# A change to a kernel

A Trainium2 kernel in raw Bass. Each change is traced through the code before it is run; then its result is given, and at the end why.

## The inputs

From the reference program:

~~~python
D_MODEL = 1024
BATCH = 1
SEQ = 128
DEPTH = 1
DEC_BATCH = 1
DEC_SEQ = 256
PAST_LEN = 128
GRID_W = 64
ATTN_HEADS = 8
KV_HEADS = 2
HEAD_DIM = 64
ATTN_WIDTH = ATTN_HEADS * HEAD_DIM
KV_WIDTH = KV_HEADS * HEAD_DIM
ROPE_THETA = 10000.0
Q_BLOCK = 128
GLA_HEADS = 4
GLA_DK = 64
GLA_DV = 128
GLA_K_WIDTH = GLA_HEADS * GLA_DK
GLA_V_WIDTH = GLA_HEADS * GLA_DV
GLA_GATE_RANK = 16
GLA_TAU = 16.0
GLA_CHUNK = 64
N_BRANCHES = 2
IN_WIDTHS = (ATTN_WIDTH, KV_WIDTH, KV_WIDTH, GLA_K_WIDTH, GLA_K_WIDTH, GLA_V_WIDTH, GLA_V_WIDTH,
             2 * GLA_GATE_RANK, N_BRANCHES * D_MODEL)
IN_TOTAL = (ATTN_WIDTH + 2 * KV_WIDTH + 2 * GLA_K_WIDTH + 2 * GLA_V_WIDTH
            + 2 * GLA_GATE_RANK + N_BRANCHES * D_MODEL)
N_GROUPS = 4
EXPERTS_PER_GROUP = 8
N_EXPERTS = N_GROUPS * EXPERTS_PER_GROUP
D_EXPERT = 256
TOP_K_INNER = 2
DEEPNORM_ALPHA = (2.0 * DEPTH) ** 0.25
DEEPNORM_BETA = (8.0 * DEPTH) ** -0.25
LN_EPS = 1e-6
RMS_EPS = 1e-6
~~~

The reference program's inputs, by name, type and shape:

~~~text
x_prompt: float32 [1, 128, 1024]
x_sample: float32 [1, 256, 1024]
cache_k: float32 [1, 1, 128, 2, 64]
cache_v: float32 [1, 1, 128, 2, 64]
state_gla_fwd: float32 [1, 1, 4, 64, 128]
state_gla_bwd: float32 [1, 1, 4, 64, 128]
c: float32 [1, 1024]
c_ctx: float32 [1024]
w_ada: float32 [1, 1024, 6144]
b_ada: float32 [1, 6144]
w_in: float32 [1, 1024, 4384]
q_norm: float32 [1, 64]
k_norm: float32 [1, 64]
gla_w_gate: float32 [1, 2, 16, 256]
gla_b_gate: float32 [1, 2, 256]
gla_norm: float32 [1, 128]
w_br_attn: float32 [1, 512, 1024]
w_br_gla: float32 [1, 512, 1024]
w_out: float32 [1, 1024, 1024]
ln1_g: float32 [1, 1024]
ln1_b: float32 [1, 1024]
router_group_w: float32 [1, 1024, 4]
router_group_b: float32 [1, 4]
router_expert_w: float32 [1, 1024, 32]
router_expert_b: float32 [1, 32]
exp_w_gate: float32 [1, 32, 1024, 256]
exp_w_up: float32 [1, 32, 1024, 256]
exp_w_down: float32 [1, 32, 256, 1024]
ln2_g: float32 [1, 1024]
ln2_b: float32 [1, 1024]
~~~

## The kernel

This version passes the check below. Parts that the changes do not touch are left out, as marked.

~~~python
import numpy as np
from contextlib import ExitStack
import concourse.bass as bass
from concourse import mybir
fp32 = mybir.dt.float32
u32 = mybir.dt.uint32
ALU = mybir.AluOpType
ACT = mybir.ActivationFunctionType
AX = mybir.AxisListType
P = 128
D = 1024
KT = D // P
N_LAT, N_CTX, N_PAST = 256, 128, 128
LAT_TILES, TILES = N_LAT // P, (N_LAT + N_CTX) // P
CTX = TILES - 1
TOKENS = TILES * P
HALF = 512
HEADS, KV, HD = 8, 2, 64
GH, DK, DV = 4, 64, 128
PAIRS = GH // 2
CHUNK = 64
RANK = 16
GROUPS, EPG, NE, DE = 4, 8, 32, 256
TOPK = 2
SLOT_ROWS = 64
ROUNDS = TOKENS // SLOT_ROWS
ALPHA = 2.0 ** 0.25
EPS = 1e-6
TAU = 16.0
BIG = 1.0e30
IN_WIDTHS = (HEADS * HD, KV * HD, KV * HD, GH * DK, GH * DK, GH * DV, GH * DV, 2 * RANK, 2 * D)
OFF = [0]
for _w in IN_WIDTHS:
    OFF.append(OFF[-1] + _w)
KVL = 2 * KV * HD + 2 * RANK
CONSTS = dict(ident=P, incl_f=P, incl_b=P, excl_f=P, excl_b=P, before=P, ones=P,
              chunks=2, selcol=2, ropeC=LAT_TILES * HD, ropeS=LAT_TILES * HD,
              iota=NE, iota_rows=P, ids=TOPK * TILES * 2, unused=2 * NE, mhalf=8)
EMPTY = 4096.0
CAT = {}
# ... lines 41 to 44 left out
NCONST = _at
LAST = 2
CHECK = 28
SERIAL = 29
def constants():
    c = np.zeros((P, NCONST + TOKENS), np.float32)
    def put(name, a):
        a = np.asarray(a, np.float32).reshape(P, -1)
        c[:, CAT[name]:CAT[name] + a.shape[1]] = a
# ... lines 54 to 88 left out
WEIGHTS = ([("ada", 0)]
           + [(x, 0) for x in ("kvl", "gqk", "vg", "q", "rg")] + [("mg", n) for n in range(4)]
           + [("br", n) for n in range(2)])
MGC = 4
PROJ = [(x, n, i) for x, n in WEIGHTS if x in ("kvl", "gqk", "vg", "q", "rg") for i in range(TILES)] \
    + [("mg", n, c) for n in range(4) for c in range(MGC)]
FIRST_MG = 5 * TILES
HEAD_JOBS = [(i, h) for i in (2, 0, 1) for j in range(HEADS // KV) for h in (j, j + HEADS // KV)]
AFTER = {j: [] for j in range(len(PROJ))}
# ... lines 98 to 112 left out
LAG = 2
PAIRED = HEADS // KV
ATT_ORDER = {2: 1, 0: 2, 1: 3}
# ... lines 116 to 132 left out
SIG_JOB = FIRST_MG + 12
SIG_BULK = (slice(0, 4), slice(8, 12), slice(4, 8), slice(12, 13))
SIG_READY = [2] * 4 + [4, 5, 6, 7]
STEPS = [x for j in range(len(PROJ)) for x in AFTER[j]]
FILL_START = 6
FILL_NORM, FILL_ROUTER, FILL_RANK, FILL_GATHER = 4, 5, 2, 4
class Banks:
    def __init__(self, ring, banks, full, read, jobs, uses, known=None):
        self.at = dict(known or {})
        for n, job in enumerate(jobs):
            b = ring[n % len(ring)]
            self.at[job] = (banks[b], full[b], read[b], uses[b])
            uses[b] += 1
    def bank(self, *job):
        return self.at[job][0]
    def claim(self, pe, *job):
        bank, _, read, k = self.at[job]
        if k:
            pe.wait_ge(read, k)
        return bank
    def filled(self, ins, *job):
        ins.then_inc(self.at[job][1], 1)
    def wait_full(self, eng, *job):
        bank, full, _, k = self.at[job]
        eng.wait_ge(full, k + 1)
        return bank
    def was_read(self, ins, *job):
        ins.then_inc(self.at[job][2], 1)
    def wait_read(self, eng, *job):
        eng.wait_ge(self.at[job][2], self.at[job][3] + 1)
HALVED = ("kvl", "gqk")
def first_jobs():
    jobs = {("modc", g): 7 for g in range(2)}
    jobs.update({("xT", 0, 0): 0, ("xT", 0, 1): 1, ("xT", 1, 0): 3, ("xT", 1, 1): 0, ("xT", 2, 0): 1, ("xT", 2, 1): 3})
    jobs.update({("ada", n): 2 for n in (0, 2, 1, 3, 4)})
    for kind, ring in zip(HALVED, ((4, 5, 6), (3, 0, 1))):
        jobs.update({("proj", kind, 0, i): ring[i] for i in range(TILES)})
    return jobs
# ... lines 171 to 183 left out
        elif kind in ("lr", "z", "kT", "qT", "gT", "pT", "score", "rows"):
# ... lines 185 to 188 left out
def main_jobs():
    jobs = []
    for j, x in enumerate(PROJ):
        jobs += [("proj",) + x for _ in range(x[0] not in HALVED)] + [step for step in AFTER[j] if step[0] == "ada" and step[1] > 4]
    jobs += [("br", c, m) for c in range(KT) for m in range(2)]
    jobs += [("wo", n, i) for i in range(TILES) for n in range(2)] + [("router",)]
    return jobs
def program(nc, T):
    ctx = ExitStack()
    with ctx:
        def sb(name, shape, dt=fp32):
            return ctx.enter_context(nc.sbuf_tensor(name, shape, dt))
        def sem(name):
            return ctx.enter_context(nc.semaphore(name))
        cst = sb("cst", [P, NCONST])
        def const(name, a=0, b=None):
            return cst[:, CAT[name] + a:CAT[name] + (CONSTS[name] if b is None else b)]
# ... lines 206 to 229 left out
        W = sb("W", [P, 2, KT * HALF])
        X = sb("X", [P, 24576])
# ... lines 232 to 235 left out
        def carve(*shape):
            n = int(np.prod(shape))
            a = X[:, at[0]:at[0] + n]
            at[0] += n
            assert at[0] <= 24576
            names = [f"x{k}" for k in range(len(shape))]
            if len(shape) > 1:
                a = a.rearrange(f"p ({' '.join(names)}) -> p {' '.join(names)}",
                                **dict(zip(names[1:], shape[1:])))
            return a
# ... lines 246 to 251 left out
        E = carve(3, 2, GH * DK)
# ... lines 253 to 256 left out
        A = carve(2, GH, P)
# ... lines 258 to 284 left out
        xr = lambda i: Y2[:, i, :]
# ... lines 286 to 291 left out
        SLOTW = 3 * KT * DE
        Wflat = W[:, :, :].rearrange("p a b -> p (a b)")
        eslot = [X[:, s * SLOTW:(s + 1) * SLOTW] for s in range(3)] + [Wflat[:, 0:SLOTW]]
        NSLOT = len(eslot)
        OVER = 2
        NY = 2
        KD = KT * DE
        def views(gate, up, down0, down1):
            return ([a.rearrange("p (k n) -> p k n", k=KT) for a in (gate, up)], [down0, down1])
        ebuf = [views(a[:, 0:KD], a[:, KD:2 * KD], a[:, 2 * KD:2 * KD + D], a[:, 2 * KD + D:3 * KD]) for a in eslot]
        PARTED = NSLOT + 1
# ... lines 303 to 306 left out
        NBUF = len(ebuf)
# ... lines 308 to 310 left out
        G = y0[:, 0:NSLOT * HALF].rearrange("p (b n) -> p b n", b=NSLOT)
# ... lines 312 to 353 left out
        h2_d = nc.dram_tensor("h2_rows", [TOKENS * 2, HALF], fp32).ap()
        mod_d = nc.dram_tensor("modulation_rows", [2, 8 * HALF], fp32).ap()
        yp_d = nc.dram_tensor("pair_rows", [TOPK * TOKENS * 2, HALF], fp32).ap()
        banks = [ctx.enter_context(nc.psum_tensor(f"bank{i}", [P, HALF], fp32)) for i in range(8)]
# ... lines 358 to 365 left out
        acc = [[banks[0], banks[3]], [banks[4], banks[7]], [banks[5], banks[2]]]
        S = {n: sem(n) for n in (
            "consts_in cond_in params_in states_in zeros_set cond_exp cond_silu x_normed pow_asked "
            "pow_done dve_step small_in kprepped qk_decayed at_masked intra_done gla_full gla_read "
            "negmax_ready q_ready pv_done gout_exp att_ready p_ready gated merged_ready mg_sig ln1_in h2_ready "
            "h2_stored exp_asked exp_done ln2_in both_ready rank_ready zeros_g lexp logg_ready "
            "onehot_ready tables_full idx_ready xTe_full xTe_ready gu_full silu_ready hid_ready hT_full "
            "hT_ready y_full y_ready moe_done ctx_out out_ready out_done table_step z_ready added "
            "settled mod_stored mod_in gate2_in slots_done round_done weights_asked weights_full "
            "w_step cleared zeros_y tok_in sel_ready alpha_ready acc_full gate_in up_in ctx_added").split()}
        x_in = [sem(f"x_in{i}") for i in range(TILES)]
        xr_in = [sem(f"xr_in{i}") for i in range(TILES)]
        fin_in = [sem(f"fin_in{i}") for i in range(TILES)]
        w_in = [sem(f"w_in{j}") for j in range(2)]
        w_free = [sem(f"w_free{j}") for j in range(2)]
        early_in = {n: sem(f"early_in{n}") for n in (1, 2, 3)}
        ada_in = [sem(f"ada_in{b}") for b in range(3)]
        half_in = {kind: sem(f"half_in_{kind}") for kind in HALVED}
        h_ready = [sem(f"h_ready{g}") for g in range(2)]
        wout_in = [sem(f"wout_in{j}") for j in range(2)]
        b_in = [sem(f"b_in{j}") for j in range(4)]
        ew_in = [sem(f"ew_in{j}") for j in range(len(ebuf))]
        ed_in = [sem(f"ed_in{j}") for j in range(len(ebuf))]
        O = {n: sem(f"over_{n}") for n in (
# ... lines 390 to 393 left out
        WJ = {w: j for j, w in enumerate(WEIGHTS)}
# ... lines 395 to 398 left out
        def bias_home(n):
            if n in (2, 3):
                return (og, tg)[n - 2], b_in[n], 16
            return abias[:, n % 2, :], b_in[n % 2], 16 * (n // 2 + 1 if n < 2 else n // 2)
        def stream(i):
            return 0 if i < LAT_TILES else 1
        block = ctx.enter_context(nc.Block())
        def load_part(eng, name, g, e, s, landed):
            src = T[name][0].rearrange("e (p k) n -> p e k n", k=KT)
            eng.dma_start(ebuf[s][0][g], pick(src, e)).then_inc(landed, 16)
        def load_gate_up(eng, e, s, landed):
            for g, name in enumerate(("exp_w_gate", "exp_w_up")):
                load_part(eng, name, g, e, s, landed)
        def load_down(eng, e, s, landed):
            if s == PARTED:
                for h in range(2):
                    eng.dma_start(ebuf[s][1][h], T["exp_w_down"][0, e].rearrange("(p h) n -> h p n", h=2)[h]).then_inc(landed, 16)
                return
            both_halves = whole[s][:, 2 * KD:3 * KD].rearrange("p (h n) -> p h n", h=2)
            src = T["exp_w_down"][0].rearrange("e (p h) n -> p e h n", h=2)
            eng.dma_start(both_halves, pick(src, e)).then_inc(landed, 16)
        def down_target(n):
            return (32 if n % NBUF == PARTED else 16) * (n // NBUF + 1)
        def pick(src, e):
            a = src[:, e:e + 1] if isinstance(e, int) else src[:, bass.ds(e, 1)]
            names = "a b c d"[0:2 * (len(a.shape) - 2) - 1]
            return a.rearrange(f"p e {names} -> p (e {names.split()[0]}) {' '.join(names.split()[1:])}")
        SENT = NE - LAST
        def settle(eng):
            eng.sem_inc(S["settled"], 1)
        def overflow(eng, again):
            eng.wait_ge(S["rank_ready"], 1)
            most = eng.value_load(maxu[0:1, 0:1], min_val=0, max_val=TOKENS)
            with eng.If(most > SLOT_ROWS):
                with eng.Fori(1, ROUNDS) as r:
                    with eng.If(r * SLOT_ROWS < most):
                        again(r)
        @block.sync
        def _(sp):
            sp.dma_start(cst[:, :], T["consts"][:, 0:NCONST]).then_inc(S["consts_in"], 16)
            def small_loads():
# ... lines 440 to 456 left out
                for d, src in enumerate((T["state_gla_fwd"], T["state_gla_bwd"])):
                    for hh in range(2):
                        sp.dma_start(Sl[hh * DK:(hh + 1) * DK, d, :, hh * DV:(hh + 1) * DV],
                                      src[0, 0].rearrange("(a b) d e -> b d a e", b=2)[hh]).then_inc(S["states_in"], 16)
            wi = T["w_in"][0].rearrange("(k p) n -> p k n", p=P)
            wa = T["w_ada"][0].rearrange("(p k) n -> p k n", k=KT)
            for i in range(TILES):
                src = T["x_sample"][0, i * P:(i + 1) * P, :] if i < LAT_TILES else T["x_prompt"][0]
                sp.dma_start(x[:, i, :], src).then_inc(x_in[i], 16)
            def load_early(n):
                sp.dma_start(early[n].rearrange("p (k n) -> p k n", k=KT), wa[:, :, n * HALF:(n + 1) * HALF])\
                    .then_inc(early_in[n], 16)
            def load_half(kind, g, landed):
                buf = W[:, WJ[kind, 0] % 2, :]
                ks = slice(4 * g, 4 * g + 4)
                if kind == "kvl":
                    w = buf[:, 0:KT * KVL].rearrange("p (k n) -> p k n", k=KT)
                    sp.dma_start(w[:, ks, 0:2 * KV * HD], wi[:, ks, OFF[1]:OFF[3]]).then_inc(landed, 16)
                    sp.dma_start(w[:, ks, 2 * KV * HD:KVL], wi[:, ks, OFF[7]:OFF[8]]).then_inc(landed, 16)
                else:
                    w = buf.rearrange("p (k n) -> p k n", k=KT)
                    sp.dma_start(w[:, ks, :], wi[:, ks, OFF[3]:OFF[3] + HALF]).then_inc(landed, 16)
            for j, (kind, n) in enumerate(WEIGHTS):
                buf = W[:, j % 2, :]
# ... lines 481 to 528 left out
            load_down(sp, 4, 4, ed_in[4])
            sp.wait_ge(S["h2_stored"], 16 * TILES)
            side.wait_full(sp, "hT", TILES - 1, 1)
            load_part(sp, "exp_w_up", 1, PARTED, PARTED, ew_in[PARTED])
            def refill_down(n):
                if n >= NBUF:
                    sp.wait_ge(S["y_full"], n - NBUF + 1)
                load_down(sp, n, n % NBUF, ed_in[n % NBUF])
            for n in range(NBUF, NE):
                if n == SERIAL + 1:
                    refill_down(SERIAL)
                sp.wait_ge(S["gu_full"], n - NBUF + 1)
                if n < NE - 1:
                    load_gate_up(sp, n, n % NBUF, ew_in[n % NBUF])
                else:
                    load_part(sp, "exp_w_gate", 0, n, n % NBUF, S["gate_in"])
                    load_part(sp, "exp_w_up", 1, n, n % NBUF, S["up_in"])
                if n == NBUF:
                    sp.dma_start(tokr, T["consts"][:, NCONST:]).then_inc(S["tok_in"], 16)
                refill_down(n - 1 if n <= SERIAL else n)
            def again(r):
                sp.wait_ge(S["round_done"], r)
                settle(sp)
                with sp.Fori(0, NE) as it:
                    sp.wait_ge(O["turn"], (r - 1) * NE + it + 1)
                    settle(sp)
                    load_gate_up(sp, it, OVER, O["w_in"])
                    load_down(sp, it, OVER, O["d_in"])
            overflow(sp, again)
# ... lines 558 to 571 left out
        def _(pool):
# ... lines 573 to 579 left out
            def power(n):
                asked[0] += 1
                pool.wait_ge(S["pow_asked"], asked[0])
                nc.gpsimd.tensor_tensor(rstd[:, 0:n], ss[:, 0:n], const("mhalf", 0, n), ALU.pow)\
                    .then_inc(S["pow_done"], 1)
# ... lines 585 to 620 left out
            def gather_rows(n):
                pool.indirect_dma_start(G[:, n % NSLOT, :], None, h2_d,
                                        bass.IndirectOffsetOnAxis(ap=gidx[:, n:n + 1], axis=0),
                                        bounds_check=2 * TOKENS - 1, oob_is_err=False).then_inc(g_in[n % NSLOT], 16)
            def scatter_rows(n, landed):
                pool.indirect_dma_start(yp_d, bass.IndirectOffsetOnAxis(ap=sidx[:, n:n + 1], axis=0),
                                        Yo[:, n % NY, :], None,
                                        bounds_check=2 * TOPK * TOKENS - 1, oob_is_err=False)\
                    .then_inc(landed, 16)
# ... lines 630 to 678 left out
            nc.gpsimd.tensor_tensor(fin(CTX, 0), fin(CTX, 0), fin(CTX, 1), ALU.add).then_inc(S["ctx_added"], 1)
# ... lines 680 to 682 left out
        def _(dve):
            V = nc.vector
            steps = [0]
            told = {}
            def step(ins):
                steps[0] += 1
                ins.then_inc(S["dve_step"], 1)
                dve.wait_ge(S["dve_step"], steps[0])
            def tell(ins, name):
                told[name] = told.get(name, 0) + 1
                ins.then_inc(S[name], 1)
                dve.wait_ge(S[name], told[name])
            powers = [0]
            def ask_power(out, in_, scale, shift):
                powers[0] += 1
                V.tensor_scalar(out, in_, scale, shift, ALU.mult, ALU.add).then_inc(S["pow_asked"], 1)
            def power(out, in_, scale, shift):
                ask_power(out, in_, scale, shift)
                dve.wait_ge(S["pow_done"], powers[0])
            def norm(src, dst):
                for g in range(2):
                    step(V.bn_stats(stats[:, g, :], src[:, g * HALF:(g + 1) * HALF]))
                step(V.bn_aggr(mv[:, :], stats[:, :, :].rearrange("p a b -> p (a b)")))
                power(ss[:, 0:1], mv[:, 1:2], 1.0, EPS)
                return V.tensor_scalar(dst, src, mv[:, 0:1], rstd[:, 0:1], ALU.subtract, ALU.mult)
            def half_stats(src, g):
                return V.bn_stats(stats[:, g, :], src[:, g * HALF:(g + 1) * HALF])
# ... lines 710 to 724 left out
            def per_head(src, h):
                return src.rearrange("p (h d) -> p h d", h=h)
            def rms(src, h, w, scale, shift, gain):
                n = h * w
                step(V.tensor_tensor(t1[:, 0:n], src, src, ALU.mult))
                step(V.tensor_reduce(ss[:, 0:h], per_head(t1[:, 0:n], h), AX.X, ALU.add))
                power(ss[:, 0:h], ss[:, 0:h], scale, shift)
                step(V.tensor_tensor(per_head(src, h), per_head(src, h),
                                     rstd[:, 0:h].unsqueeze(2).to_broadcast([P, h, w]), ALU.mult))
                return V.tensor_tensor(per_head(src, h), per_head(src, h),
                                       gain.unsqueeze(1).to_broadcast([P, h, w]), ALU.mult)
            def rope(src, h, i):
                n, w4 = h * HD, HD // 4
                C = const("ropeC", i * HD, (i + 1) * HD).unsqueeze(1).to_broadcast([P, h, HD])
                sn = const("ropeS", i * HD, (i + 1) * HD).rearrange("p (a b c) -> p a b c", a=2, b=2)
                step(V.tensor_tensor(per_head(t1[:, 0:n], h), per_head(src, h), C, ALU.mult))
                v = src.rearrange("p (h a b c) -> p h a b c", h=h, a=2, b=2)
                o = t2[:, 0:n].rearrange("p (h a b c) -> p h a b c", h=h, a=2, b=2)
                for b in range(2):
                    step(V.tensor_tensor(o[:, :, :, b, :], v[:, :, :, 1 - b, :],
                                         sn[:, :, b, :].unsqueeze(1).to_broadcast([P, h, 2, w4]), ALU.mult))
                step(V.tensor_tensor(t1[:, 0:n], t1[:, 0:n], t2[:, 0:n], ALU.add))
            def modulation(n):
                bank = main.wait_full(dve, "ada", n)
                bias, landed, target = bias_home(n)
                dve.wait_ge(landed, target)
                if n == 11:
                    dve.wait_ge(S["mod_stored"], 16 * 4)
                ins = V.tensor_tensor(part[:, n % 4, :], bank[:, :], bias, ALU.add)
                main.was_read(ins, "ada", n)
# ... lines 755 to 761 left out
            def normed(i):
                dve.wait_ge(x_in[i], 16)
                tell(norm(x[:, i, :], x[:, i, :]), "x_normed")
# ... lines 765 to 788 left out
            def block_rows(hh):
                return slice(hh * DK, (hh + 1) * DK)
# ... lines 791 to 927 left out
                tell(V.tensor_tensor(mT[:, :, c, :], by_tile[0], by_tile[1], ALU.add), "merged_ready")
            for i in range(TILES):
                for n in range(2):
                    cols = slice(n * HALF, (n + 1) * HALF)
                    dve.wait_ge(S["mod_in"], 16 * 6)
                    bank = main.wait_full(dve, "wo", n, i)
                    ins = V.tensor_tensor(x1(i)[:, cols], bank[:, :], g1b[:, stream(i), cols], ALU.mult)
                    main.was_read(ins, "wo", n, i)
                    main.wait_read(dve, "wo", n, i)
                    dve.wait_ge(xr_in[i], 16)
                    step(V.scalar_tensor_tensor(x1(i)[:, cols], xr(i)[:, cols], ALPHA, x1(i)[:, cols],
                                                ALU.mult, ALU.add))
                    step(half_stats(x1(i), n))
                dve.wait_ge(S["ln1_in"], 32)
                step(norm_affine(x1(i), x1(i), ln1(0), ln1(1), have_stats=True))
                normed = PTr[:, 0:2, :].rearrange("p a n -> p (a n)")
                tell(norm_affine(x1(i), normed, sc2b[:, stream(i), :], sh2b[:, stream(i), :], halves=h2_halves(i)),
                     "h2_ready")
            bank = main.wait_full(dve, "router")
# ... lines 947 to 951 left out
            def wide(a, n):
                return a.unsqueeze(2).to_broadcast([P, TILES, n])
            def ramp(n):
                return const("iota", 0, n).unsqueeze(1).to_broadcast([P, TILES, n])
            def first_of(values, best, tmp, out, n):
                step(V.tensor_tensor(tmp, values, wide(best, n), ALU.is_equal))
                step(V.scalar_tensor_tensor(tmp, tmp, -64.0, ramp(n), ALU.mult, ALU.add))
                step(V.tensor_reduce(rv[:, 7, :], tmp, AX.X, ALU.min))
                step(V.tensor_tensor(out, tmp, wide(rv[:, 7, :], n), ALU.is_equal))
# ... lines 961 to 991 left out
            def tables(r):
# ... lines 993 to 1000 left out
                V.tensor_copy(back[:, :], banks[4][:, 0:NE]).then_inc(ready, 1)
                V.tensor_scalar(rkj, rkj, -float(SLOT_ROWS), None, ALU.add).then_inc(S["table_step"], 1)
                dve.wait_ge(S["table_step"], r + 1)
                if not isinstance(r, int):
                    row_weights(r)
            def row_weights(r):
                lat, ctx = (wl, wc) if isinstance(r, int) else (wlo, wco)
                V.tensor_scalar(ctx[:, :], banks[4][:, NE:2 * NE], 2.0 * N_LAT, None, ALU.is_ge).then_inc(S["w_step"], 1)
                dve.wait_ge(S["w_step"], 3 * r + 1)
                V.tensor_tensor(ctx[:, :], ctx[:, :], banks[4][:, 2 * NE:3 * NE], ALU.mult).then_inc(S["w_step"], 1)
                dve.wait_ge(S["w_step"], 3 * r + 2)
                V.tensor_tensor(lat[:, :], banks[4][:, 2 * NE:3 * NE], ctx[:, :], ALU.subtract).then_inc(S["w_step"], 1)
                dve.wait_ge(S["w_step"], 3 * r + 3)
            tables(0)
            step(V.tensor_copy(gf[:, :], banks[4][:, NE:2 * NE]))
# ... lines 1016 to 1029 left out
            def gate_times_up(n):
                dve.wait_ge(S["silu_ready"], n + 1)
                V.tensor_tensor(hid, sg, gub[n % 2][:, P:2 * P], ALU.mult).then_inc(S["hid_ready"], 1)
            def hidden(n):
                dve.wait_ge(S["hT_full"], n + 1)
                V.tensor_copy(hidT, banks[1][:, 0:P]).then_inc(S["hT_ready"], 1)
            def gains(n):
                if n:
                    dve.wait_ge(S["y_ready"], n)
                step(V.tensor_scalar(gw, g2r[:, 0, :], wl[:, n:n + 1], None, ALU.mult))
                step(V.scalar_tensor_tensor(gw, g2r[:, 1, :], wc[:, n:n + 1], gw, ALU.mult, ALU.add))
            def evict(n):
                dve.wait_ge(S["y_full"], n + 1)
                if n < NY:
                    dve.wait_ge(S["cleared"], 16 * LAST)
                else:
                    dve.wait_ge(scattered[n % NY], (n // NY) * 16)
                V.tensor_tensor(Yo[:, n % NY, :], banks[6][:, :], gw, ALU.mult).then_inc(S["y_ready"], 1)
            def add_pair(i):
                dve.wait_ge(fin_in[i], 32)
                V.tensor_tensor(fin(i, 0), fin(i, 0), fin(i, 1), ALU.add).then_inc(S["added"], 1)
            def experts(r):
                dve.wait_ge(S["y_ready"], CHECK)
                tables(r)
                settle(dve)
                with dve.Fori(0, NE) as it:
# ... lines 1056 to 1058 left out
                    dve.wait_ge(O["gw_step"], 4 * n + 2)
                    V.tensor_scalar(gw, g2r[:, 0, :], wnow[:, 0:1], None, ALU.mult).then_inc(O["gw_step"], 1)
                    dve.wait_ge(O["gw_step"], 4 * n + 3)
                    V.scalar_tensor_tensor(gw, g2r[:, 1, :], wnow[:, 1:2], gw, ALU.mult, ALU.add)\
# ... lines 1063 to 1067 left out
                    dve.wait_ge(O["gw_step"], 4 * n + 4)
                    dve.wait_ge(O["y_full"], n + 1)
                    settle(dve)
                    V.tensor_tensor(Yoo, banks[6][:, :], gw, ALU.mult).then_inc(O["y_ready"], 1)
                    dve.wait_ge(O["y_ready"], n + 1)
                    settle(dve)
            dve.wait_ge(S["gate2_in"], 16 * 4)
            gate_times_up(0)
            for n in range(NE):
                if n == CHECK:
                    overflow(dve, experts)
                hidden(n)
                if n < SERIAL and n + 1 < NE:
                    gate_times_up(n + 1)
                gains(n)
                if n == NE - 1:
                    add_pair(0)
                evict(n)
                if n >= SERIAL and n + 1 < NE:
                    gate_times_up(n + 1)
                if n == NBUF:
                    dve.wait_ge(S["tok_in"], 16)
                    for e in range(LAST):
                        ins = V.tensor_scalar(sel[e], tokr, gf[:, SENT + e:SENT + e + 1], None, ALU.is_equal)
                    ins.then_inc(S["sel_ready"], 1)
                    V.tensor_scalar(alphaI, ident, ALPHA, None, ALU.mult).then_inc(S["alpha_ready"], 1)
            add_pair(1)
            dve.wait_ge(S["ln2_in"], 32)
            for i in range(TILES):
                f = fin(i, 0)
                dve.wait_ge(S["acc_full"], i + 1)
                for h in range(2):
                    ins = V.bn_stats(stats[:, h, :], acc[i][h][:, :])
# ... lines 1101 to 1117 left out
        def _(act):
            A_ = nc.scalar.activation
# ... lines 1120 to 1122 left out
            def bias_rows(n):
                bias, landed, _ = bias_home(n)
                act.dma_start(bias[0:2, :], T["b_ada"][0:1, n * HALF:(n + 1) * HALF].to_broadcast([2, HALF]))\
                    .then_inc(landed, 16)
            def ada_half(h):
                n, ks = 4 + h // 2, slice(4 * (h % 2), 4 * (h % 2) + 4)
                act.dma_start(ada_ring[h % 3].rearrange("p (k n) -> p k n", k=4),
                              T["w_ada"][0].rearrange("(p k) n -> p k n", k=KT)[:, ks, n * HALF:(n + 1) * HALF])\
                    .then_inc(ada_in[h % 3], 16)
# ... lines 1132 to 1135 left out
            def x_columns(i):
                for g in range(2):
                    bank = side.wait_full(act, "xT", i, g)
                    side.was_read(A_(hT[:, i, 4 * g:4 * g + 4, :].rearrange("p k t -> p (k t)"), bank[:, :], ACT.Copy),
                                  "xT", i, g)
# ... lines 1141 to 1149 left out
            def evict_projection(j):
                kind, n, i = PROJ[j]
                bank = main.wait_full(act, "proj", kind, n, i)
                dst = {"kvl": lambda: kvl[:, i, :], "gqk": lambda: gqk[:, i].rearrange("p a b -> p (a b)"),
                       "vg": lambda: vg[:, i, :], "q": lambda: q[:, i, :], "rg": lambda: rg[:, i, :],
                       "mg": lambda: mgs[:, MGC * n + i, :]}[kind]()
                ins = A_(dst, bank[:, 0:dst.shape[1]], ACT.Sigmoid if j > SIG_JOB else ACT.Copy)
                main.was_read(ins, "proj", kind, n, i)
                if j > SIG_JOB:
                    main.wait_read(act, "proj", kind, n, i)
                    act.sem_inc(S["mg_sig"], 1)
# ... lines 1161 to 1247 left out
                        .then_inc(S["mod_in"], 16)
            for o in range(2):
                for st in range(2):
                    act.dma_start(g2r[o * SLOT_ROWS:(o + 1) * SLOT_ROWS, st, :],
                                  mod_d[st:st + 1, (6 + o) * HALF:(7 + o) * HALF].to_broadcast([SLOT_ROWS, HALF]))\
                        .then_inc(S["gate2_in"], 16)
            main.wait_full(act, "br", KT - 1, 1)
            for t in range(TILES):
                src = T["x_sample"][0, t * P:(t + 1) * P, :] if t < LAT_TILES else T["x_prompt"][0]
                act.dma_start(xr(t), src).then_inc(xr_in[t], 16)
            act.wait_ge(S["merged_ready"], KT)
            for j in range(2):
                act.dma_start(ln1(j), (T["ln1_g"], T["ln1_b"])[j].to_broadcast([P, D])).then_inc(S["ln1_in"], 16)
            for i in range(TILES):
                for g in range(2):
                    bank = side.wait_full(act, "hT", i, g)
                    side.was_read(A_(h2T[:, i, 4 * g:4 * g + 4, :].rearrange("p k t -> p (k t)"), bank[:, :], ACT.Copy),
                                  "hT", i, g)
            act.wait_ge(S["h2_ready"], TILES)
# ... lines 1267 to 1271 left out
            A_(rv[:, 3, :], rv[:, 3, :], ACT.Exp).then_inc(S["exp_done"], 1)
            def tokens(b, done):
                A_(xTe[:, b].rearrange("p k n -> p (k n)"), banks[0][:, :], ACT.Copy).then_inc(done, 1)
            def experts(r):
                with act.Fori(0, NE) as it:
                    n = (r - 1) * NE + it
                    act.wait_ge(O["xTe_full"], n + 1)
                    settle(act)
                    A_(xTo, banks[0][:, :], ACT.Copy).then_inc(O["xTe_ready"], 1)
                    act.wait_ge(O["gu_full"], n + 1)
                    settle(act)
                    A_(sgo, banks[5][:, 0:P], ACT.Silu).then_inc(O["silu_ready"], 1)
            act.wait_ge(S["xTe_full"], 1)
            tokens(0, S["xTe_ready"])
            for n in range(NE):
                act.wait_ge(S["gu_full"], n + 1)
                if n:
                    act.wait_ge(S["hid_ready"], n)
                A_(sg, gub[n % 2][:, 0:P], ACT.Silu).then_inc(S["silu_ready"], 1)
                if n + 1 < NE:
                    act.wait_ge(S["xTe_full"], n + 2)
                    tokens((n + 1) % 2, S["xTe_ready"])
                if n == CHECK:
                    overflow(act, experts)
            act.wait_ge(S["out_ready"], TILES + 1)
            act.dma_start(T["o_prompt"][0][:, HALF:D], fin(CTX, 0)[:, HALF:D]).then_inc(S["out_done"], 16)
        @block.tensor
        def _(pe):
            mm, tp = nc.tensor.matmul, nc.tensor.transpose
            def weights(*w):
                j = WJ[w]
                pe.wait_ge(w_in[j % 2], WCOUNT[w])
                return W[:, j % 2, :]
            def used(ins, *w):
                ins.then_inc(w_free[WJ[w] % 2], 1)
# ... lines 1307 to 1329 left out
            def columns(bank, at, n):
                main.wait_read(pe, "ada", n)
                for j in range(4):
                    ins = mm(bank[:, at + 2 * j:at + 2 * j + 2], part[:, n % 4, j * P:(j + 1) * P], const("selcol"),
                             start=True, stop=True)
                return ins
            def keep_busy(count):
                for _ in range(count):
                    mm(banks[6][:, :], ident, cst[:, 0:HALF], start=True, stop=True)
            def x_transposes(i):
                pe.wait_ge(S["x_normed"], i + 1)
                for g in range(2):
                    bank = side.claim(pe, "xT", i, g)
                    for j in range(4):
                        k = 4 * g + j
                        ins = tp(bank[:, j * P:(j + 1) * P], x[:, i, k * P:(k + 1) * P], ident)
                    side.filled(ins, "xT", i, g)
# ... lines 1347 to 1386 left out
            def project(kind, n, i):
                w = weights(kind, n)
                w = w.rearrange("p (k n) -> p k n", k=KT)
                bank = main.claim(pe, "proj", kind, n, i)
                for k in range(KT):
                    ins = mm(bank[:, :], hT[:, i, k, :], w[:, k, :], start=k == 0, stop=k == KT - 1)
                main.filled(ins, "proj", kind, n, i)
                if i == TILES - 1:
                    main.wait_full(pe, "proj", kind, n, i)
                    used(pe.nop(), kind, n)
            def project_gate(n, c):
                w = weights("mg", n).rearrange("p (k n) -> p k n", k=KT)
                bank = main.claim(pe, "proj", "mg", n, c)
                for k in range(KT):
                    ins = mm(bank[:, 0:TOKENS], w[:, k, c * P:(c + 1) * P], hT[:, :, k, :], start=k == 0, stop=k == KT - 1)
                main.filled(ins, "proj", "mg", n, c)
                if c == MGC - 1:
                    main.wait_full(pe, "proj", "mg", n, c)
                    used(pe.nop(), "mg", n)
            def intra(a):
                pe.wait_ge(S["at_masked"], 2 * a + 2)
                if a == 0:
                    main.wait_read(pe, "proj", "vg", 0, TILES - 1)
                for d in range(2):
                    for h in range(GH):
                        ins = mm(outb[a][:, h * DV:(h + 1) * DV], A[:, d, h, :], vg[:, a, h * DV:(h + 1) * DV],
                                 start=d == 0 and h == 0, stop=False, skip_group_check=True)
                ins.then_inc(S["intra_done"], 1)
# ... lines 1415 to 1445 left out
            def four(job, src):
                bank = side.claim(pe, *job)
                for j in range(4):
                    ins = tp(bank[:, j * P:(j + 1) * P], src(j), ident)
                side.filled(ins, *job)
# ... lines 1451 to 1579 left out
            def second_transposes(i):
                pe.wait_ge(S["h2_ready"], i + 1)
                for g in range(2):
                    four(("hT", i, g), lambda jj: h2_pick(i, 4 * g + jj))
# ... lines 1584 to 1612 left out
            def index_tables(r):
                mm(banks[4][:, 0:2 * NE], ident, const("unused"), start=True, stop=False)
                pe.wait_ge(S["onehot_ready"], r + 1)
                for j in range(TOPK * TILES):
                    ins = mm(banks[4][:, 0:2 * NE], Rk[j], idr[:, j].rearrange("p c n -> p (c n)"),
                             start=False, stop=j == TOPK * TILES - 1)
                if not isinstance(r, int):
                    ins = weight_table()
                ins.then_inc(S["tables_full"], 1)
            def weight_table():
                for j in range(TOPK * TILES):
                    ins = mm(banks[4][:, 2 * NE:3 * NE], Rk[j], idrw[:, j], start=j == 0, stop=j == TOPK * TILES - 1,
                             skip_group_check=True)
                return ins
            def tokens(rows, done):
                g = rows.rearrange("p (q c) -> p q c", c=4)
                for c in range(4):
                    ins = tp(banks[0][:, c * P:(c + 1) * P], g[:, :, c], ident)
                ins.then_inc(done, 1)
            def last_gate_up(bank, x_, w, done):
                wg, wu = ebuf[w][0]
                for landed, a, b, wx in ((S["gate_in"], 0, P, wg), (S["up_in"], P, 2 * P, wu)):
                    pe.wait_ge(landed, 16)
                    for k in range(KT):
                        h, c = k // 4, k % 4
                        for hh in range(2):
                            ins = mm(bank[hh * 64:hh * 64 + 64, a:b], x_[:, c, h * 64:h * 64 + 64],
                                     wx[:, k, hh::2], start=k == 0 and a == 0, stop=k == KT - 1,
                                     skip_group_check=True)
                ins.then_inc(done, 1)
            def gate_up(bank, x_, w, done):
                wg, wu = ebuf[w][0]
                for k in range(KT):
# ... lines 1646 to 1648 left out
                    else:
                        parts = [(0, P, lambda hh: wg[:, k, hh::2]),
                                 (P, 2 * P, lambda hh: wu[:, k, hh::2])]
                    for a, b, rhs in parts:
                        for hh in range(2):
                            ins = mm(bank[hh * 64:hh * 64 + 64, a:b], x_[:, c, h * 64:h * 64 + 64],
                                     rhs(hh), start=k == 0 and a == 0, stop=k == KT - 1,
                                     skip_group_check=True)
                ins.then_inc(done, 1)
            def down(wd, done, hT_=None):
                hT_ = hidT if hT_ is None else hT_
                for hh in range(2):
                    for o in range(2):
                        ins = mm(banks[6][o * 64:o * 64 + 64, :], hT_[:, hh * 64:hh * 64 + 64],
                                 wd[hh][:, o * HALF:(o + 1) * HALF], start=hh == 0, stop=hh == 1,
                                 skip_group_check=True)
                ins.then_inc(done, 1)
            def next_tokens(n):
                pe.wait_ge(g_in[n % NSLOT], (n // NSLOT + 1) * 16)
                if n:
                    pe.wait_ge(S["xTe_ready"], n)
                tokens(G[:, n % NSLOT, :], S["xTe_full"])
            def next_gate_up(n):
                if n < NE - 1:
                    pe.wait_ge(ew_in[n % NBUF], (n // NBUF + 1) * 32)
                pe.wait_ge(S["xTe_ready"], n + 1)
                if n >= 2:
                    pe.wait_ge(S["hid_ready"], n - 1)
                work = gate_up if n < NE - 1 else last_gate_up
                work(gub[n % 2], xTe[:, n % 2], n % NBUF, S["gu_full"])
            def hidden(n):
                pe.wait_ge(S["hid_ready"], n + 1)
                if n:
                    pe.wait_ge(S["hT_ready"], n)
                tp(banks[1][:, 0:P], hid, ident).then_inc(S["hT_full"], 1)
            def next_down(n):
                pe.wait_ge(ed_in[n % NBUF], down_target(n))
                pe.wait_ge(S["hT_ready"], n + 1)
                if n:
                    pe.wait_ge(S["y_ready"], n)
                down(ebuf[n % NBUF][1], S["y_full"])
            def residual(i, h):
                mm(acc[i][h][:, :], alphaI, x1(i)[:, h * HALF:(h + 1) * HALF], start=True, stop=False,
                   skip_group_check=True)
            def add_rows(e, i, h):
                half = slice(h * SLOT_ROWS, (h + 1) * SLOT_ROWS)
                return mm(acc[i][h][:, :], sel[e][half, i * P:(i + 1) * P], Yo[half, (SENT + e) % NY, :],
                          start=False, stop=e == LAST - 1, skip_group_check=True)
            def experts(r):
                pe.wait_ge(S["xTe_ready"], CHECK + 2)
                pe.wait_ge(S["hid_ready"], CHECK + 1)
                pe.wait_ge(S["hT_ready"], CHECK)
                pe.wait_ge(S["y_ready"], CHECK)
                index_tables(r)
                settle(pe)
                with pe.Fori(0, NE) as it:
                    done = (r - 1) * NE + it + 1
                    pe.wait_ge(O["g_in"], 16 * done)
                    settle(pe)
                    tokens(Go, O["xTe_full"])
                    pe.wait_ge(O["w_in"], 32 * done)
                    settle(pe)
                    pe.wait_ge(O["xTe_ready"], done)
                    settle(pe)
                    gate_up(banks[5], xTo.rearrange("p (k n) -> p k n", k=4), OVER, O["gu_full"])
                    pe.wait_ge(O["hid_ready"], done)
                    settle(pe)
                    tp(banks[1][:, 0:P], hido, ident).then_inc(O["hT_full"], 1)
                    pe.wait_ge(O["hT_ready"], done)
                    settle(pe)
                    pe.wait_ge(O["d_in"], 16 * done)
                    settle(pe)
                    down(ebuf[OVER][1], O["y_full"], hidTo)
                    pe.wait_ge(O["y_ready"], done)
                    settle(pe)
            index_tables(0)
# ... lines 1725 to 1728 left out
            pe.wait_ge(S["weights_asked"], 1)
            weight_table().then_inc(S["weights_full"], 1)
            side.wait_read(pe, "rank")
            side.wait_read(pe, "count")
            for n in range(NE):
                if n == CHECK:
                    overflow(pe, experts)
                    pe.nop().then_inc(S["slots_done"], 1)
                    pe.wait_ge(S["sel_ready"], 1)
                    pe.wait_ge(S["alpha_ready"], 1)
                    residual(0, 1)
                if n < SERIAL:
                    next_gate_up(n + 1)
                if n == NE - 1:
                    pe.wait_ge(S["y_ready"], NE - 1)
                    for h in range(2):
                        add_rows(0, 0, h)
                hidden(n)
                if n + 2 < NE:
                    next_tokens(n + 2)
                if n == CHECK:
                    residual(1, 0)
                elif n == CHECK + 1:
                    residual(1, 1)
                elif n == SENT:
                    pe.wait_ge(S["xTe_ready"], NE)
                    residual(0, 0)
                elif n == SENT + 1:
                    residual(2, 1)
                next_down(n)
                if n >= SERIAL and n + 1 < NE:
                    next_gate_up(n + 1)
            for i in range(TILES):
                if i == TILES - 1:
                    residual(2, 0)
                if i:
                    for h in range(2):
                        add_rows(0, i, h)
                if i < TILES - 1:
                    pe.wait_ge(S["added"], i + 1)
                else:
                    pe.wait_ge(S["ctx_added"], 1)
                for h in range(2):
                    mm(acc[i][h][:, :], ident, fin(i, 0)[:, h * HALF:(h + 1) * HALF], start=False, stop=False,
                       skip_group_check=True)
                if i == 0:
                    pe.wait_ge(S["y_ready"], NE)
                for h in range(2):
                    ins = add_rows(1, i, h)
                ins.then_inc(S["acc_full"], 1)
_INS = ["x_prompt", "x_sample", "cache_k", "cache_v", "state_gla_fwd", "state_gla_bwd", "c", "c_ctx", "w_ada",
        "b_ada", "w_in", "q_norm", "k_norm", "gla_w_gate", "gla_b_gate", "gla_norm", "w_br_attn", "w_br_gla",
        "w_out", "ln1_g", "ln1_b", "router_group_w", "router_group_b", "router_expert_w", "router_expert_b",
        "exp_w_gate", "exp_w_up", "exp_w_down", "ln2_g", "ln2_b"]
_OUTS = [("o_prompt", (1, N_CTX, D)), ("o_sample", (1, N_LAT, D)), ("o_k", (1, 1, N_CTX, KV, HD)),
         ("o_v", (1, 1, N_CTX, KV, HD)), ("o_sf", (1, 1, GH, DK, DV)), ("o_sb", (1, 1, GH, DK, DV))]
def kernel(**inputs):
    import concourse.bacc as _bacc
    from concourse.bass_utils import run_bass_kernel_spmd as _run
    nc = _bacc.Bacc("TRN2", target_bir_lowering=False, num_devices=1)
    arrays = {n: np.ascontiguousarray(inputs[n]) for n in _INS}
    arrays["consts"] = constants()
    tensors = {n: nc.dram_tensor(n, a.shape, fp32, kind="ExternalInput").ap() for n, a in arrays.items()}
    for n, shape in _OUTS:
        tensors[n] = nc.dram_tensor(n, shape, fp32, kind="ExternalOutput").ap()
    program(nc, tensors)
    r = _run(nc, [arrays], core_ids=[0])
    return tuple(r.results[0][n] for n, _ in _OUTS)
~~~

## The check

Each version is built for the chip and then run in the instruction-level simulator with its race detector on. The run must end, and the outputs must be finite and agree with the reference within bounds. A version can fail by a data race, a semaphore race, a deadlock, NaN or inf, wrong values, a read of memory that it has not written, or a refusal by the build. The simulator fills memory that was never written with NaN and refuses most reads of bytes that still belong to an earlier tile.

## Change 1, to the kernel above

~~~diff
--- before.py
+++ after.py
@@ -372,9 +372,8 @@
             "onehot_ready tables_full idx_ready xTe_full xTe_ready gu_full silu_ready hid_ready hT_full "
             "hT_ready y_full y_ready moe_done ctx_out out_ready out_done table_step z_ready added "
             "settled mod_stored mod_in gate2_in slots_done round_done weights_asked weights_full "
-            "w_step cleared zeros_y tok_in sel_ready alpha_ready acc_full gate_in up_in ctx_added").split()}
+            "w_step cleared zeros_y tok_in sel_ready alpha_ready acc_full gate_in up_in down_in ctx_added").split()}
         x_in = [sem(f"x_in{i}") for i in range(TILES)]
-        xr_in = [sem(f"xr_in{i}") for i in range(TILES)]
         fin_in = [sem(f"fin_in{i}") for i in range(TILES)]
         w_in = [sem(f"w_in{j}") for j in range(2)]
         w_free = [sem(f"w_free{j}") for j in range(2)]
@@ -535,8 +534,8 @@
                     sp.wait_ge(S["y_full"], n - NBUF + 1)
                 load_down(sp, n, n % NBUF, ed_in[n % NBUF])
             for n in range(NBUF, NE):
-                if n == SERIAL + 1:
-                    refill_down(SERIAL)
+                if n == NE - 2:
+                    refill_down(NE - 3)
                 sp.wait_ge(S["gu_full"], n - NBUF + 1)
                 if n < NE - 1:
                     load_gate_up(sp, n, n % NBUF, ew_in[n % NBUF])
@@ -545,7 +544,12 @@
                     load_part(sp, "exp_w_up", 1, n, n % NBUF, S["up_in"])
                 if n == NBUF:
                     sp.dma_start(tokr, T["consts"][:, NCONST:]).then_inc(S["tok_in"], 16)
-                refill_down(n - 1 if n <= SERIAL else n)
+                if n != NE - 2:
+                    refill_down(n - 1)
+            sp.wait_ge(S["y_full"], NE - NBUF)
+            last_down = T["exp_w_down"][0, NE - 1].rearrange("(p h) n -> h p n", h=2)
+            for hh, landed in enumerate((ed_in[(NE - 1) % NBUF], S["down_in"])):
+                sp.dma_start(ebuf[(NE - 1) % NBUF][1][hh], last_down[hh]).then_inc(landed, 16)
             def again(r):
                 sp.wait_ge(S["round_done"], r)
                 settle(sp)
@@ -934,7 +938,7 @@
                     ins = V.tensor_tensor(x1(i)[:, cols], bank[:, :], g1b[:, stream(i), cols], ALU.mult)
                     main.was_read(ins, "wo", n, i)
                     main.wait_read(dve, "wo", n, i)
-                    dve.wait_ge(xr_in[i], 16)
+                    dve.wait_ge(x_in[i], 32)
                     step(V.scalar_tensor_tensor(x1(i)[:, cols], xr(i)[:, cols], ALPHA, x1(i)[:, cols],
                                                 ALU.mult, ALU.add))
                     step(half_stats(x1(i), n))
@@ -1077,13 +1081,13 @@
                 if n == CHECK:
                     overflow(dve, experts)
                 hidden(n)
-                if n < SERIAL and n + 1 < NE:
+                if n != SERIAL and n + 1 < NE:
                     gate_times_up(n + 1)
                 gains(n)
                 if n == NE - 1:
                     add_pair(0)
                 evict(n)
-                if n >= SERIAL and n + 1 < NE:
+                if n == SERIAL:
                     gate_times_up(n + 1)
                 if n == NBUF:
                     dve.wait_ge(S["tok_in"], 16)
@@ -1254,7 +1258,7 @@
             main.wait_full(act, "br", KT - 1, 1)
             for t in range(TILES):
                 src = T["x_sample"][0, t * P:(t + 1) * P, :] if t < LAT_TILES else T["x_prompt"][0]
-                act.dma_start(xr(t), src).then_inc(xr_in[t], 16)
+                act.dma_start(xr(t), src).then_inc(x_in[t], 16)
             act.wait_ge(S["merged_ready"], KT)
             for j in range(2):
                 act.dma_start(ln1(j), (T["ln1_g"], T["ln1_b"])[j].to_broadcast([P, D])).then_inc(S["ln1_in"], 16)
@@ -1288,9 +1292,9 @@
                 if n:
                     act.wait_ge(S["hid_ready"], n)
                 A_(sg, gub[n % 2][:, 0:P], ACT.Silu).then_inc(S["silu_ready"], 1)
-                if n + 1 < NE:
-                    act.wait_ge(S["xTe_full"], n + 2)
-                    tokens((n + 1) % 2, S["xTe_ready"])
+                for m in {SERIAL: (SERIAL + 1, SERIAL + 2)}.get(n, (n + 1,) if n < SERIAL else ()):
+                    act.wait_ge(S["xTe_full"], m + 1)
+                    tokens(m % 2, S["xTe_ready"])
                 if n == CHECK:
                     overflow(act, experts)
             act.wait_ge(S["out_ready"], TILES + 1)
@@ -1655,9 +1659,11 @@
                                      rhs(hh), start=k == 0 and a == 0, stop=k == KT - 1,
                                      skip_group_check=True)
                 ins.then_inc(done, 1)
-            def down(wd, done, hT_=None):
+            def down(wd, done, hT_=None, second=None):
                 hT_ = hidT if hT_ is None else hT_
                 for hh in range(2):
+                    if hh and second is not None:
+                        pe.wait_ge(second, 16)
                     for o in range(2):
                         ins = mm(banks[6][o * 64:o * 64 + 64, :], hT_[:, hh * 64:hh * 64 + 64],
                                  wd[hh][:, o * HALF:(o + 1) * HALF], start=hh == 0, stop=hh == 1,
@@ -1686,7 +1692,7 @@
                 pe.wait_ge(S["hT_ready"], n + 1)
                 if n:
                     pe.wait_ge(S["y_ready"], n)
-                down(ebuf[n % NBUF][1], S["y_full"])
+                down(ebuf[n % NBUF][1], S["y_full"], second=S["down_in"] if n == NE - 1 else None)
             def residual(i, h):
                 mm(acc[i][h][:, :], alphaI, x1(i)[:, h * HALF:(h + 1) * HALF], start=True, stop=False,
                    skip_group_check=True)
@@ -1735,33 +1741,31 @@
                     overflow(pe, experts)
                     pe.nop().then_inc(S["slots_done"], 1)
                     pe.wait_ge(S["sel_ready"], 1)
-                    pe.wait_ge(S["alpha_ready"], 1)
-                    residual(0, 1)
-                if n < SERIAL:
+                if n != SERIAL and n + 1 < NE:
                     next_gate_up(n + 1)
-                if n == NE - 1:
-                    pe.wait_ge(S["y_ready"], NE - 1)
-                    for h in range(2):
-                        add_rows(0, 0, h)
                 hidden(n)
                 if n + 2 < NE:
                     next_tokens(n + 2)
-                if n == CHECK:
+                if n == CHECK - 4:
+                    pe.wait_ge(S["alpha_ready"], 1)
+                    residual(0, 1)
+                elif n == CHECK - 3:
+                    residual(1, 1)
+                elif n == CHECK:
                     residual(1, 0)
-                elif n == CHECK + 1:
-                    residual(1, 1)
-                elif n == SENT:
+                next_down(n)
+                if n == SERIAL:
                     pe.wait_ge(S["xTe_ready"], NE)
                     residual(0, 0)
-                elif n == SENT + 1:
-                    residual(2, 1)
-                next_down(n)
-                if n >= SERIAL and n + 1 < NE:
                     next_gate_up(n + 1)
+            for h in range(2):
+                add_rows(0, 0, h)
+            residual(2, 0)
+            residual(2, 1)
+            for h in range(2):
+                add_rows(0, 1, h)
             for i in range(TILES):
                 if i == TILES - 1:
-                    residual(2, 0)
-                if i:
                     for h in range(2):
                         add_rows(0, i, h)
                 if i < TILES - 1:
~~~

### Trace

1. Hunks in order.
 - Semaphores: `down_in` added, the three `xr_in` removed.
 - SP refill loop: `refill_down(NE - 3)` at n=30, `refill_down(n - 1)` at every other n, and expert 31's down weights loaded as two halves on `ed_in[...]` and `S["down_in"]`.
 - DVE attention-output loop: waits `x_in[i]` at 32.
 - DVE expert loop: only n=29 keeps the late `gate_times_up`.
 - ACT: `xr(t)` loads count on `x_in[t]`.
 - ACT expert loop: n=29 evicts tokens 30 and 31, later trips none.
 - PE `down`/`next_down`: optional wait on `down_in` before the second half.
 - PE loop: `residual` calls move (banks 3, 7, 0, 5, 2), gate_up(31) moves ahead of down(30), and `add_rows(0, ...)` moves to the tail.

2. Number of slots. `PARTED = NSLOT + 1` is 5 and `load_down(sp, 4, 4, ed_in[4])` loads slot 4. The line of `ebuf`'s extension is left out; slots 0 to 5 give NBUF=6.

3. SP loop by hand.
 - n=6: gate/up 6 after gu_full 1, then `refill_down(5)`, which has no wait as 5<6.
 - n=7: down 6 after y_full 1. n=29: down 28 after y_full 23.
 - n=30: down 29 first (y_full 24), gate/up 30 after gu_full 25, and no refill at the end.
 - n=31: gate and up after gu_full 26, `refill_down(30)` after y_full 25.
 - After the loop: y_full 26, then expert 31's halves.

 Every expert's down weights are loaded exactly once.

4. Is slot 1 free for expert 31, and do the counts fit? Slot 1 held expert 25, and y_full 26 means down(25) completed. `ed_in[1]` sees experts 1, 7, 13, 19, 25 at 16 each, 80, then half 0 brings 96. `down_target(31)` is 16*(5+1)=96. Could half 1 meet that wait? No, it counts on `down_in`. Could expert 25's load be still counting? No: down(25) ran after `ed_in[1]` reached 80. The Trainium skill's DMA page says only the full increment means landed, and each half has its own wait.

5. Shapes of the halves. `"(p h) n -> h p n"` at h=2 gives [128,1024] rows 2p+hh; `ebuf[1][1][hh]` is a D-wide slice, 1024 columns. `load_down` places the same rows, by `"e (p h) n -> p e h n"`. In `down`, hh=0 uses `wd[0]`, then `pe.wait_ge(second, 16)` precedes the first read of `wd[1]`. For n<31 and the overflow path `second` is None. The wait sits inside an accumulation group, but only PE writes bank 6 there and `evict` waits on y_full.

6. `x_in` doubled. Can wait 16 in `normed` be met by the `xr` DMA, or 32 too early? ACT issues `xr(t)` only after `main.wait_full(act, "br", KT - 1, 1)`. That bank follows projections from `hT`, which came through `x_normed`, which DVE increments after its wait of 16. So the first load had landed fully before the second starts. The value 32 then needs both full sixteens, and the write of `xr(i)` is complete. No other printed line reads `x_in`.

7. PE expert order by hand.
 - n=0: gate_up(1), hidden(0), tokens(2), down(0).
 - n=24: gate_up(25), hidden(24), tokens(26), wait alpha_ready, residual(0,1), down(24).
 - n=28: gate_up(29), hidden(28), tokens(30), residual(1,0), down(28).
 - n=29: hidden(29), tokens(31), down(29), wait xTe_ready 32, residual(0,0), gate_up(30).
 - n=30: gate_up(31), hidden(30), down(30). n=31: hidden(31), down(31).

8. ACT against this. At n=28 it evicts tokens(29), so xTe_ready is 30, just what `experts` demands with `CHECK + 2`. At n=29 it waits gu_full 30 and hid_ready 29, does Silu 29, then waits xTe_full 31 and 32. Tokens(31) on PE needs hidden(29), which needs hid_ready 30, which needs that Silu, already issued: no cycle. Tokens(31) writes `xTe[:,1]`, last read by gate_up(29), finished by gu_full 30. Tokens(30) writes `xTe[:,0]`, read by gate_up(28), also finished. PE's bank 0 transposes for 31 wait xTe_ready 31.

9. DVE against this. n=28: hidden, gate_times_up(29), evict(28). n=29: hidden, evict(29), gate_times_up(30). n=30: hidden(30), gate_times_up(31), evict(30). Gate_times_up(31) needs Silu 31, which needs gu_full 32 and hid_ready 31. Gate_up(31) precedes hidden(30) on PE and waits only xTe_ready 32, hid_ready 30, gate_in and up_in, all available. `hid` is overwritten only after hT_full 31, so transpose 30 has read it. `sg` is protected by ACT's hid_ready wait. No deadlock and no overwrite.

10. `hidT` at the tail: DVE hidden(31) comes after evict(30), which waited y_full 31. Bank 6: down(31) waits y_ready 31. Bank 1: transpose 31 waits hT_ready 31. All closed.

11. Residuals moved early. Do banks 3 and 7 have users in trips 24 to 28? The loop's printed banks are 0, 1, 4, 6 and `gub`, whose definition is left out. Before the change residual(0,1) at 28 and residual(1,1) at 29 were followed by gate_up 30 and 31 into both `gub` banks; had either been bank 3 or 7, `start` would have cleared it. Overflow touches 0, 1, 4, 5, 6. So 3 and 7 survive. `alpha_ready` comes from DVE trip 6, after its earlier bank reads; `tok_in` is issued at SP n=6, so the wait at 24 ends.

12. Bank 4: residual(1,0) still follows the overflow at 28. Bank 0: residual(0,0) follows xTe_ready 32, its last reader. Banks 5 and 2 are started after hidden(31), hence after hid_ready 32, when both `gub` banks are consumed.

13. `add_rows(0, ...)` lost its own `y_ready, NE - 1` wait. `next_down(31)` performs `pe.wait_ge(S["y_ready"], n)` with n=31 on the same queue, so Yo slot 0 (expert 30) is written. `sel_ready` was waited at 28. Tiles 0 and 1 are added before the loop and tile 2 inside it, each once and after its residual. Row 1 still waits y_ready 32 and carries `stop`.

14. Overflow on SP: `again` now lies behind y_full 26 and gu_full 26. When PE reaches 28, y_full reaches 28 and gu_full 29, so SP passes. Slot 2 held expert 26, done.

15. Could late loads (`fin`, `ln2`) overwrite weights because gate_up(31) now precedes down(30)? The wait of the `fin` loads is left out; a wait on gu_full 32 standing for down(30) would be hurt. Printed lines show nothing of that kind; this stays a residual risk.

16. Weighing. Nothing printed fails. The riskiest new access is the read of `wd[1]` for expert 31, closed by `pe.wait_ge(second, 16)`; next is `add_rows(0, 0, h)`, closed by `next_down(31)`'s y_ready wait. The forecast is a pass.

Verdict before the run: it passes the check (chance of passing: 85 in 100).

### Result

The version passed the check. It also gave the right result on a Trainium2 chip.

## Why change 1 passed

A near version deadlocked:

~~~text
DeadlockException: Deadlock detected!
simulate(): machine quiescent with 17 timeline(s) still parked — deadlock:
  Core 0: ACT waits for PE, PE waits for ACT.
  The program has branches, so an instruction said to be still to come may never run.
  Core 0: ACT is stuck at I-2795 (EventSemaphore, just before kernel.py:1294): gu_full (Sem159) is 30 and must be >= 31. PE I-5460 (Matmult, kernel.py:1658) would add 1, but come
~~~

From that version to this one:

~~~diff
--- before.py
+++ after.py
@@ -1293,7 +1293,7 @@
                     act.wait_ge(S["hid_ready"], n)
                 A_(sg, gub[n % 2][:, 0:P], ACT.Silu).then_inc(S["silu_ready"], 1)
-                if n + 1 < NE:
-                    act.wait_ge(S["xTe_full"], n + 2)
-                    tokens((n + 1) % 2, S["xTe_ready"])
+                for m in {SERIAL: (SERIAL + 1, SERIAL + 2)}.get(n, (n + 1,) if n < SERIAL else ()):
+                    act.wait_ge(S["xTe_full"], m + 1)
+                    tokens(m % 2, S["xTe_ready"])
                 if n == CHECK:
                     overflow(act, experts)
~~~

The easiest place to break is the order of gate_up(30) and the `xTe` evictions. In trip 29, PE now runs `pe.wait_ge(S["xTe_ready"], NE)`, then `residual(0, 0)` into bank 0, and only then `next_gate_up(n + 1)`. So all 32 evictions must be possible while `gu_full` is still 30.

ACT's `{SERIAL: (SERIAL + 1, SERIAL + 2)}` allows this. After Silu 29 it waits `xTe_full` 31 and 32 and evicts tokens 30 and 31, bringing `xTe_ready` to 32. PE passes and issues gate_up(30).

The near version kept `tokens((n + 1) % 2, ...)` once per trip. Eviction of tokens 31 then fell in trip 30, behind `act.wait_ge(S["gu_full"], n + 1)` = 31, while PE held gate_up(30) behind `xTe_ready` 32. The message says so: `gu_full` "is 30 and must be >= 31", with ACT and PE waiting for each other. PE's exact wait is cut off in the message; from the code it is this one.

The kernel before the change could evict once per trip because its `xTe_ready, NE` wait stood in trip 30, after gate_up(30) had been issued at the end of trip 29.

The rule comes from the code and the message: on in-order queues, a wait may not precede the instruction its own producer needs.

The trace in hindsight. Step 8 decided it: tokens 30 and 31 are both evicted in ACT's trip 29, on waits of `xTe_full` 31 and 32, with no cycle; step 7 had put the `xTe_ready` 32 wait before gate_up(30).

Steps 2, 11 and 12 rested on left-out lines: the extension of `ebuf` and the definition of `gub`. Step 11 argued indirectly, from the earlier kernel's order.
The result settles step 15's open doubt for this run and for the chip: no late load was seen to overwrite weights. Whether the overflow rounds of step 14 ran is not shown.

To carry over. When a wait for a final semaphore count moves ahead of an instruction on an in-order queue, check that the engine producing that count does not itself wait for that instruction first, and move the producer's work ahead as well if it does.
